# Hybrid attention and mLSTM block with a top-4 mixture of experts

A Trainium2 kernel in raw Bass, and a series of changes to it. Each change is traced through the code, then its result is given.

The kernel normalises 512 tokens, runs four mLSTM heads and four heads of attention groups, merges both with sigmoid gates, and then sends the tokens through 32 experts with four chosen per token. The sync engine streams weights into ring slots, the tensor engine multiplies and transposes into the eight-bank PSUM tensor `ps`, and the scalar and vector engines evacuate it and do the activations, masks and norms. GPSIMD builds tables, gathers token rows for each expert and scatters the weighted results. Semaphores with absolute counts order the engines, and the class `Chain` counts same-engine steps inside and outside loops. A branch under `many(...)` handles experts that get more than 128 tokens, in three further passes over all experts.

## The inputs

The reference program's inputs, by name, type and shape:

~~~text
x: float32 [1, 512, 1024]
positions: int32 [1, 512]
g_mix: float32 [1, 1024]
w_in: float32 [1, 1024, 10760]
conv_qk: float32 [1, 4, 2048]
b_if: float32 [1, 8]
g_mlstm_norm: float32 [1, 1024]
w_attn_out: float32 [1, 512, 1024]
w_mlstm_out: float32 [1, 1024, 1024]
w_mix_out: float32 [1, 1024, 1024]
g_ffn: float32 [1, 1024]
w_router: float32 [1, 1024, 32]
b_router: float32 [1, 32]
w_gate_up: float32 [1, 32, 1024, 2048]
b_gate_up: float32 [1, 32, 2048]
w_down: float32 [1, 32, 1024, 1024]
b_down: float32 [1, 32, 1024]
g_final: float32 [1024]
~~~

## The kernel

This version passes the check below. Parts that the changes do not touch are left out, as marked.

~~~python
from contextlib import ExitStack
import numpy as np
import concourse.bass as bass
from concourse import mybir
F32 = mybir.dt.float32
BF16 = mybir.dt.bfloat16
I32 = mybir.dt.int32
U32 = mybir.dt.uint32
ALU = mybir.AluOpType
ACT = mybir.ActivationFunctionType
AX = mybir.AxisListType
P = 128
BANK = 512
NEG = -1.0e30
RMS_EPS = 1e-5
LN_EPS = 1e-5
ROPE_THETA = 500000.0
WINDOW0 = 128
SWIGLU_LIMIT = 7.0
SWIGLU_ALPHA = 1.702
TOP_K = 4
ABSENT = 4096
DMA = 16
class Chain:
    def __init__(self, eng, sem):
        self.eng, self.sem, self.total, self.base, self.n = eng, sem, 0, 0, 0
    def begin(self, turn, per_turn):
        self.total += self.n
        self.per, self.base, self.n = per_turn, self.total + turn * per_turn, 0
    def end(self, turns):
        assert self.n == self.per, f"{self.n} steps in a turn, not {self.per}"
        self.total += turns * self.per
        self.base, self.n = self.total, 0
    def mark(self, ins):
        self.n += 1
        ins.then_inc(self.sem, 1)
    def settle(self):
        self.eng.wait_ge(self.sem, self.base + self.n)
    def step(self, ins):
        self.mark(ins)
        self.settle()
class Region:
    def __init__(self, nc, start, end):
        self.nc, self.at, self.end = nc, start, end
    def tensor(self, name, shape, dt=F32):
# ... lines 46 to 53 left out
def hybrid_block(nc, x, positions, g_mix, w_in, conv_qk, b_if, g_mlstm_norm, w_attn_out, w_mlstm_out, w_mix_out,
                 g_ffn, w_router, b_router, w_gate_up, b_gate_up, w_down, b_down, g_final, out):
    _, T, D = x.shape
    NT = T // P
    KD = D // P
    E = w_router.shape[2]
    F = w_down.shape[2]
    F2 = 2 * F
    H = 4
    G = 3
    DH = 128
    MDH = D // H
    QK_SCALE = float(DH) ** -0.5
    MK_SCALE = float(MDH) ** -0.5
    TAPS = conv_qk.shape[1]
    CT = 2 * D // P
    ROT = DH // 4
    HALF = ROT // 2
    AW = G * H * DH
    AQ, AK, AV = 0, AW, 2 * AW
    MQ = 3 * AW
    MK, MV, MO, MI = MQ + D, MQ + 2 * D, MQ + 3 * D, MQ + 4 * D
    MF = MI + H
    GA = MF + H
    GM = GA + D
    assert T == BANK and DH == P and MDH == 2 * P and w_in.shape[2] == GM + D and F == D and E == 32
    def chunked(w):
        return w.rearrange("(k p) n -> p k n", p=P)
# ... lines 82 to 86 left out
    xn_rows = nc.dram_tensor("xn_rows", (T, D), F32).ap()
    y_rows = nc.dram_tensor("y_rows", (T * TOP_K, D), F32).ap()
# ... lines 89 to 106 left out
    GMIX, GFFN, GMEM = TAPS * CT, TAPS * CT + KD, TAPS * CT + 2 * KD
    RING = 12 * F2 * 4
# ... lines 109 to 116 left out
    VN = MDH + 2
    vN = mem.tensor("vN", [P, NT, VN])
    wexp = mem.tensor("wexp", [P, NT, T])
    AT = mem.tensor("AT", [P, NT, T])
# ... lines 121 to 150 left out
    SC = T + 2 * P
# ... lines 152 to 215 left out
    with ctx:
        ps = ctx.enter_context(nc.psum_tensor("ps", [P, 8, BANK], F32))
        def sem(name):
            return ctx.enter_context(nc.semaphore(name))
# ... lines 220 to 245 left out
        dn_in = [sem(f"dn_in{s}") for s in range(KD // 2)]
        gu_used, dn_used, te_ready, sel_ready, meta_mm, meta_ready, gathered, xg_T, xT_ready, up_read, gt_ready, sg_ready2, act_ready, act_T, actT_ready, gcur_ready, y_ready, y_stored = (
            sem(n) for n in ("gu_used", "dn_used", "te_ready", "sel_ready", "meta_mm", "meta_ready", "gathered", "xg_T", "xT_ready",
                             "up_read", "gt_ready", "sg_ready2", "act_ready", "act_T", "actT_ready", "gcur_ready", "y_ready", "y_stored"))
        all_stored, gfin_in, f_sum, f_square, f_var, f_std, o_ready, o_stored = (
            sem(n) for n in ("all_stored", "gfin_in", "f_sum", "f_square", "f_var", "f_std", "o_ready", "o_stored"))
        pool_over, dve_over, act_over = sem("pool_over"), sem("dve_over"), sem("act_over")
        y_in = [sem(f"y_in{i}") for i in range(NT)]
        xn_stored = [sem(f"xn_stored{i}") for i in range(NT)]
        TABLES = ("ident", "wif", "ce", "rows", "raw", "vN", "amask", "cmask", "slots", "sel")
        made = {name: n + 1 for n, name in enumerate(TABLES)}
        N_MEM, N_ATT, N_MRG = 8, 3 * G, 8
        ATT0 = N_MEM * H
        MRG0 = ATT0 + N_ATT * H
        MIX0 = MRG0 + N_MRG * (KD // 2)
        def mem_cols(h):
            return [c + MDH * h + P * u for c in (MQ, MK, MV, MO) for u in range(2)]
        def att_cols(h):
            return [c + H * DH * g + DH * h for c in (AQ, AK, AV) for g in range(G)]
        def col(expr):
            return bass.ds(expr, P)
        yfin = guw[:].rearrange("p (i a) n -> p i (a n)", i=NT)
        gfin = dnw[:, 0, :]
        def many(eng):
            eng.wait_ge(flag_ready, 1)
            return eng.value_load(flag[0:1, 0:1], min_val=0, max_val=1)
        def extra(b, e):
            return (b - 1) * E + e
        block = ctx.enter_context(nc.Block())
        @block.sync
        def _(sp):
# ... lines 277 to 294 left out
            with sp.Fori(1, H) as h:
                for j, c in enumerate([sp.snap(c) for c in mem_cols(h)]):
                    sp.wait_ge(w_used, N_MEM * (h - 1) + j + 1)
                    nc.sync.dma_start(wring[:, j, :].rearrange("p (k n) -> p k n", n=P), w_in_v[:, :, col(c)]).then_inc(w_in_slot[j], DMA)
            nc.sync.dma_start(brt[:], b_router[0:1, :].to_broadcast([P, E])).then_inc(router_in, DMA)
            nc.sync.dma_start(wr[:], chunked(w_router[0])).then_inc(router_in, DMA)
            for j, c in enumerate(att_cols(0)):
# ... lines 302 to 320 left out
            merge_tiles(0, ATT0 + N_ATT * (H - 1))
            with sp.Fori(1, KD // 2) as b:
                merge_tiles(b, MRG0 + N_MRG * (b - 1))
            for k in range(KD):
                sp.wait_ge(w_used, MRG0 + N_MRG * (KD // 2 - 1) + k + 1)
                nc.sync.dma_start(wring[:, k, :], wmix_v[:, k, :]).then_inc(w_in_slot[k], DMA)
            sp.wait_ge(merged, KD)
            def load_gu(e, s):
                nc.sync.dma_start(guw[:, s, :], gu_v[:, bass.ds(e, 1), s, :].rearrange("p a n -> p (a n)")).then_inc(gu_in[s], DMA)
            def load_dn(e, s):
                nc.sync.dma_start(dnw[:, 2 * s:2 * s + 2, :],
                                  dn_v[:, bass.ds(e, 1), 2 * s:2 * s + 2, :].rearrange("p a k n -> p (a k) n")).then_inc(dn_in[s], DMA)
            def store_normed():
# ... lines 334 to 375 left out
        def _(pool):
            own = Chain(pool, pool_step)
            g = nc.gpsimd
            def table(name, ins):
                ins.then_inc(tables, 1)
                pool.wait_ge(tables, made[name])
# ... lines 382 to 399 left out
            own.step(g.memset(bsp[32:64], 0.0))
            pool.wait_ge(brow_in, 6 * DMA)
            hi, lo = slice(64, P), slice(96, P)
            own.step(g.tensor_copy(bsp[0:E], brow[0:E]))
# ... lines 404 to 407 left out
            g.tensor_copy(bsp[lo], brow[lo]).then_inc(bias_ready, 1)
            pool.wait_ge(bias_ready, 1)
            own.step(g.memset(amask[:, :, 0:T + P], 0.0))
            m0, m1, m2 = amask[:, :, 0:T], amask[:, :, T:T + P], amask[:, :, T + P:SC]
# ... lines 412 to 415 left out
            own.step(g.affine_select(out=m1, in_=m1, compare_op=ALU.is_ge, fill=NEG, base=0,
                                     pattern=[[0, NT], [-1, P]], channel_multiplier=1))
            pool.wait_ge(m4_ready, 1)
            table("amask", g.affine_select(out=m2, in_=m2, compare_op=ALU.is_ge, fill=NEG, base=0,
                                  pattern=[[0, NT], [-1, P]], channel_multiplier=1))
# ... lines 421 to 425 left out
            for q in (0, 64):
                own.step(g.affine_select(out=sel[q:q + E], in_=sel[q:q + E], compare_op=ALU.not_equal, fill=1.0, base=0,
                                         pattern=[[-1, E], [0, P]], channel_multiplier=1))
            table("sel", g.affine_select(out=sel[96:P], in_=sel[96:P], compare_op=ALU.not_equal, fill=1.0, base=0,
                                  pattern=[[-1, E], [0, P]], channel_multiplier=1))
            own.settle()
            pool.wait_ge(mix_mm, 2 * NT)
            own.step(g.memset(xg[:], 0.0))
            own.step(g.iota(iota_e[:], pattern=[[1, E]], base=0, channel_multiplier=0, allow_small_or_imprecise_dtypes=True))
            own.step(g.iota(iota_k[:], pattern=[[1, TOP_K]], base=0, channel_multiplier=0, allow_small_or_imprecise_dtypes=True))
            own.step(g.iota(tokf[:, 0, :], pattern=[[P, NT]], base=-ABSENT, channel_multiplier=1,
                            allow_small_or_imprecise_dtypes=True))
            own.step(g.iota(tokf[:, 1, :], pattern=[[TOP_K * P, NT]], base=-ABSENT, channel_multiplier=TOP_K,
# ... lines 439 to 443 left out
            g.affine_select(out=tri[:], in_=onesb[:], compare_op=ALU.is_gt, fill=0.0, base=0,
                            pattern=[[1, P]], channel_multiplier=-1).then_inc(late_tables, 1)
            pool.wait_ge(tbl_ready, 4)
            for i in range(NT):
                pool.wait_ge(xn_stored[i], DMA)
            def table_of(e, m):
                pool.wait_ge(meta_mm, m)
                g.tensor_copy(te[:], tbl[:, bass.ds(e, 1), :, :].rearrange("p a i v -> p (a i) v")).then_inc(te_ready, 1)
            def gather(e, m, xi):
                pool.wait_ge(meta_ready, 2 * (m + 1))
                pool.wait_ge(gathered, DMA * xi)
                pool.wait_ge(xg_T, 2 * xi)
                own.step(g.tensor_copy(gidx[:], idx_of[:, bass.ds(e, 1), 0]))
                g.tensor_tensor(pool_tick[:], pool_tick[:], pool_tick[:], ALU.mult)
                g.indirect_dma_start(out=xg[:], out_offset=None, in_=xn_rows,
                                     in_offset=bass.IndirectOffsetOnAxis(ap=gidx[:, 0:1], axis=0),
                                     bounds_check=T - 1, oob_is_err=False).then_inc(gathered, DMA)
            def scatter(e, gi):
                pool.wait_ge(y_ready, 2 * (gi + 1))
                pool.wait_ge(y_stored, DMA * gi)
                own.step(g.tensor_copy(sidx[:], idx_of[:, bass.ds(e, 1), 1]))
                g.tensor_tensor(pool_tick[:], pool_tick[:], pool_tick[:], ALU.mult)
                g.indirect_dma_start(out=y_rows, out_offset=bass.IndirectOffsetOnAxis(ap=sidx[:, 0:1], axis=0),
                                     in_=yw[:], in_offset=None,
                                     bounds_check=T * TOP_K - 1, oob_is_err=False).then_inc(y_stored, DMA)
# ... lines 469 to 476 left out
                table_of(e + 2, e + 2)
                scatter(e - 1, e - 1)
                own.end(E - 1)
            scatter(E - 1, E - 1)
            pool.wait_ge(y_stored, DMA * E)
            with pool.If(many(pool) > 0):
                common, own = own, Chain(pool, pool_over)
                with pool.Fori(1, NT) as b:
                    with pool.Fori(0, E) as e:
                        n = extra(b, e)
                        own.begin(n, 2)
                        table_of(e, E + 2 + n)
                        gather(e, E + 2 + n, E + 1 + n)
                        scatter(e, E + n)
                        pool.wait_ge(y_stored, DMA * (E + 1 + n))
                        own.end((NT - 1) * E)
                own = common
            g.engine_nop().then_inc(all_stored, 1)
        @block.tensor
        def _(pe):
            mm, tr = nc.tensor.matmul, nc.tensor.transpose
            pe.wait_ge(tables, made["ident"])
            pe.wait_ge(vec_in, 4 * DMA)
            tr(ps[:, 7, 0:88], vrow[:, :], ident[0:88, 0:88]).then_inc(vecT_done, 1)
            pe.wait_ge(tables, made["rows"])
            tr(ps[:, 6, 0:1], frow[0:1, 0, :], ident[0:1, 0:1])
            tr(ps[:, 6, 1:2], frow[0:1, 1, :], ident[0:1, 0:1]).then_inc(vecT_done, 1)
            def transpose_rows(ready, used, done, i):
                pe.wait_ge(ready, i + 1)
                for b in range(2):
                    if i >= 2:
                        pe.wait_ge(done, 2 * (i - 2) + b + 1)
                    for k in range(4):
                        last = tr(ps[:, 2 * (i % 2) + b, k * P:(k + 1) * P], xw[:, i % 2, (4 * b + k) * P:(4 * b + k + 1) * P], ident[:])
                    last.then_inc(used, 1)
# ... lines 512 to 518 left out
            def project(slot, uses, bank, rhs=xnT, nk=KD):
                pe.wait_ge(w_in_slot[slot], DMA * uses)
                for k in range(nk):
                    last = mm(ps[:, bank, :], wring[:, slot, k * P:(k + 1) * P], rhs[:, k, :], start=(k == 0), stop=(k == nk - 1))
                last.then_inc(w_used, 1)
# ... lines 524 to 579 left out
            def att_head(h):
                for j in range(N_ATT):
                    pe.wait_ge(proj_out, ATT0 + N_ATT * h + j - (1 if j else 0))
                    if j < 2:
                        pe.wait_ge(att_ready, NT * h)
                    project(j, h + 1 + (H if j < N_MEM else 0), j % 2)
                for g in range(G):
                    pe.wait_ge(proj_out, ATT0 + N_ATT * h + 2 * G + g + 1)
                    for i in range(NT):
                        src = avraw[:, g, i * P:(i + 1) * P] if g == 0 else avraw[:, g, i:T:NT]
                        last = tr(ps[:, (6, 7, 5)[g], i * P:(i + 1) * P], src, ident[:])
                    last.then_inc(av_T, 1)
                def scores(r):
                    b = 2 + 2 * (r % 2)
                    if r >= 2:
                        pe.wait_ge(smax_ready, NT * h + r - 1)
                    q = lambda g: qk[:, g, r:T:NT]
                    mm(ps[:, b, :], q(0), qk[:, G, :], start=True, stop=True)
                    mm(ps[:, b + 1, 0:P], q(1), qk[:, G + 1, r:T:NT], start=True, stop=True)
                    mm(ps[:, b + 1, P:2 * P], q(2), qk[:, G + 2, r:T:NT], start=True, stop=True).then_inc(s_mm, 1)
                pe.wait_ge(rot_ready, h + 1)
                scores(0)
                pe.wait_ge(vh_ready, G * (h + 1))
                scores(1)
                for r in range(NT):
                    pe.wait_ge(pr_ready, NT * h + r + 1)
                    pe.wait_ge(pT_dve, NT * h + r)
                    pe.wait_ge(pT_act, NT * h + r)
                    for m in range(6):
                        last = tr(ps[:, 6 + m // 4, (m % 4) * P:(m % 4 + 1) * P], pr[:, r % 2, m * P:(m + 1) * P], ident[:])
                        if m == 3:
                            last.then_inc(pr_T, 1)
                    last.then_inc(pr_T, 1)
                    if r + 2 < NT:
                        scores(r + 2)
                    pe.wait_ge(pT_act, NT * h + r + 1)
                    pe.wait_ge(pT_dve, NT * h + r + 1)
                    if r >= 2:
                        pe.wait_ge(att_ready, NT * h + r - 1)
                    for m in range(6):
                        v = vh[:, 0, m, :] if m < NT else vh[:, m - NT + 1, r, :]
                        last = mm(ps[:, r % 2, 0:P], v, pT[:, m, :], start=(m == 0), stop=(m == 5))
                    last.then_inc(pv_mm, 1)
            att_head(0)
            with pe.Fori(1, H) as h:
                att_head(h)
            def merge_step(b):
                for u in range(2):
                    for j, (rhs, nk) in enumerate(((xnT, KD), (xnT, KD), (attT, H), (memT, KD))):
                        if j < 2:
                            pe.wait_ge(sg_ready, 4 * b)
                        else:
                            pe.wait_ge(merged, 2 * b)
                        project(4 * u + j, 2 * H + b + 1, 4 * u + j, rhs, nk)
            pe.wait_ge(att_ready, NT * H)
            pe.wait_ge(mem_ready, 2 * H)
            merge_step(0)
            with pe.Fori(1, KD // 2) as b:
                merge_step(b)
            pe.wait_ge(merged, KD)
            for i in range(NT):
# ... lines 641 to 643 left out
                    for k in range(KD):
                        if i == 0 and n == 0:
                            pe.wait_ge(w_in_slot[k], DMA * (2 * H + KD // 2 + 1))
                        last = mm(ps[:, 4 + 2 * (i % 2) + n, :], mergedT[:, k, i * P:(i + 1) * P], wring[:, k, n * BANK:(n + 1) * BANK],
                                  start=(k == 0), stop=(k == KD - 1))
                    last.then_inc(mix_mm, 1)
            for i in range(NT):
                transpose_rows(hw_ready, hw_used, xn2T_ready, i)
            pe.wait_ge(router_in, 2 * DMA)
            for i in range(NT):
                pe.wait_ge(xn2T_ready, 2 * (i + 1))
                if i == 0:
                    pe.wait_ge(h_ready, 2 * NT)
# ... lines 657 to 669 left out
            def slots_of(m):
                pe.wait_ge(sel_ready, NT * (m + 1))
                for i in range(NT):
                    last = mm(ps[:, TB1, 0:4], sels[:, i, :], te[:, i, :], start=(i == 0), stop=(i == NT - 1))
                last.then_inc(meta_mm, 1)
            def rows_T(m, xi):
                pe.wait_ge(gathered, DMA * (xi + 1))
                for b, bank in enumerate((TB0, TB1)):
                    if b == 1:
                        pe.wait_ge(meta_ready, 2 * (m + 1))
                    for k in range(4):
                        last = tr(ps[:, bank, k * P:(k + 1) * P], xg[:, (4 * b + k) * P:(4 * b + k + 1) * P], ident[:])
                    last.then_inc(xg_T, 1)
            def gate_up(e, xi, gi):
                pe.wait_ge(xT_ready, 2 * (xi + 1))
                pe.wait_ge(up_read, gi)
                for n in range(4):
                    mm(ps[:, GUB + n, :], sel[:, bass.ds(e, 1), :].rearrange("p a s -> p (a s)"), bsp[:, n * BANK:(n + 1) * BANK],
                       start=True, stop=False)
                for k in range(KD):
                    pe.wait_ge(gu_in[k], DMA * (gi + 1))
                    for n in range(4):
                        last = mm(ps[:, GUB + n, :], xT[:, k, :], guw[:, k, n * BANK:(n + 1) * BANK], start=False, stop=(k == KD - 1))
                    last.then_inc(gu_used, 1)
            def down(e, gi):
                pe.wait_ge(actT_ready, 2 * (gi + 1))
                pe.wait_ge(y_ready, 2 * gi)
                for n in range(2):
                    mm(ps[:, DNB + n, :], sel[:, bass.ds(e, 1), :].rearrange("p a s -> p (a s)"),
                       bsp[:, F2 + n * BANK:F2 + (n + 1) * BANK], start=True, stop=False)
                for k in range(KD):
                    if k % 2 == 0:
                        pe.wait_ge(dn_in[k // 2], DMA * (gi + 1))
                    for n in range(2):
                        last = mm(ps[:, DNB + n, :], actT[:, k, :], dnw[:, k, n * BANK:(n + 1) * BANK], start=False, stop=(k == KD - 1))
                    if k % 2:
                        last.then_inc(dn_used, 1)
            def act_rows_T(gi, xi):
                pe.wait_ge(act_ready, gi + 1)
                pe.wait_ge(xT_ready, 2 * (xi + 1))
                for b, bank in enumerate((TB0, TB1)):
                    for k in range(4):
                        last = tr(ps[:, bank, k * P:(k + 1) * P], act[:, (4 * b + k) * P:(4 * b + k + 1) * P], ident[:])
                    last.then_inc(act_T, 1)
# ... lines 714 to 717 left out
            slots_of(1)
            gate_up(0, 0, 0)
            pe.wait_ge(meta_ready, 4)
            slots_of(2)
            rows_T(2, 1)
            act_rows_T(0, 1)
            with pe.Fori(1, E) as e:
                gate_up(e, e, e)
                pe.wait_ge(actT_ready, 2 * e)
                slots_of(e + 2)
                rows_T(e + 2, e + 1)
                down(e - 1, e - 1)
                act_rows_T(e, e + 1)
            down(E - 1, E - 1)
            with pe.If(many(pe) > 0):
                with pe.Fori(1, NT) as b:
                    with pe.Fori(0, E) as e:
                        n = extra(b, e)
                        slots_of(E + 2 + n)
                        rows_T(E + 2 + n, E + 1 + n)
# ... lines 738 to 741 left out
        def _(sc):
# ... lines 743 to 762 left out
            def mem_head(h, first=False):
                sc.wait_ge(conv_ready, 4 * h)
                for j in range(4):
                    sc.wait_ge(w_used, N_MEM * h + j + 1)
                    nc.scalar.copy(raw[:, j, TAPS - 1:], ps[:, j % 2, :]).then_inc(proj_out, 1)
                if first:
                    sc.wait_ge(gate_cols, 1)
                    a(expE[:], ceT[:, :, 32:32 + H], ACT.Exp).then_inc(gate_cols, 1)
                    sc.wait_ge(sines_done, 1)
                    for n in range(H):
                        sc.wait_ge(nmb_mm, n + 1)
                        nc.scalar.copy(nmb[:, n, :], ps[:, 6 + n % 2, :]).then_inc(nmb_ready, 1)
                for u in range(2):
                    sc.wait_ge(w_used, N_MEM * h + 4 + u + 1)
                    sc.wait_ge(mv_T, 2 * h)
                    nc.scalar.copy(mvraw[:, u, :], ps[:, u, :]).then_inc(proj_out, 1)
                sc.wait_ge(conv_ready, 4 * (h + 1))
                sc.wait_ge(at_mm, NT * h)
                a(qkf[:], cv[:], ACT.Silu).then_inc(qk_ready, 1)
                for u in range(2):
                    sc.wait_ge(w_used, N_MEM * h + 6 + u + 1)
                    sc.wait_ge(mem_ready, 2 * h)
                    a(sgo[:, u, :], ps[:, u, :], ACT.Sigmoid).then_inc(proj_out, 1)
                sc.wait_ge(cols_ready, 3 * (h + 1))
                sc.wait_ge(at_ready, NT * h)
                for j in range(NT):
                    a(wexp[:, j, j * P:(j + 1) * P], nmd[:, j * P:(j + 1) * P], ACT.Exp, bias=ch[:, j:j + 1]).then_inc(wexp_ready, 1)
                    if j < NT - 1:
                        a(wexp[:, j, (j + 1) * P:T], nmb[:, bass.ds(h, 1), (j + 1) * P:T].rearrange("p a t -> p (a t)"),
                          ACT.Exp, bias=ch[:, j:j + 1]).then_inc(wexp_ready, 1)
                for b in range(2):
                    sc.wait_ge(mv_T, 2 * h + b + 1)
                    sc.wait_ge(num_mm, NT * h)
                    nc.scalar.copy(vN[:, 2 * b:2 * b + 2, 0:MDH], ps[:, 2 + b, :].rearrange("p (i c) -> p i c", i=2)).then_inc(vN_ready, 1)
                sc.wait_ge(hvar_ready, h + 1)
                a(mrs[:, 0, :], mrs[:, 0, :], ACT.Sqrt).then_inc(hstd_ready, 1)
            mem_head(0, first=True)
            with sc.Fori(1, H) as h:
                mem_head(h)
            def att_head(h):
                for j in range(2 * G):
                    sc.wait_ge(w_used, ATT0 + N_ATT * h + j + 1)
                    nc.scalar.copy(qk[:, j, :], ps[:, j % 2, :]).then_inc(proj_out, 1)
                for g in range(G):
                    sc.wait_ge(w_used, ATT0 + N_ATT * h + 2 * G + g + 1)
                    nc.scalar.copy(avraw[:, g, :], ps[:, g % 2, :]).then_inc(proj_out, 1)
                for g in range(G):
                    sc.wait_ge(av_T, G * h + g + 1)
                    nc.scalar.copy(vh[:, g, :, :].rearrange("p i c -> p (i c)"), ps[:, (6, 7, 5)[g], :]).then_inc(vh_ready, 1)
                def weights(r):
                    sc.wait_ge(smax_ready, NT * h + r + 1)
                    a(pr[:, r % 2, :], sm[:, r % 2, :], ACT.Exp, bias=smax[:, r % 2, 1:2], scale=QK_SCALE,
                      accum_out=smax[:, r % 2, 2:3]).then_inc(exp_ready, 1)
                weights(0)
                for r in range(NT):
                    if r + 1 < NT:
                        weights(r + 1)
                    sc.wait_ge(pr_T, 2 * (NT * h + r) + 1)
                    nc.scalar.copy(pT[:, 0:4, :].rearrange("p m c -> p (m c)"), ps[:, 6, :]).then_inc(pT_act, 1)
            att_head(0)
            with sc.Fori(1, H) as h:
                att_head(h)
            def merge_step(b):
                for u in range(2):
                    for j in range(2):
                        sc.wait_ge(w_used, MRG0 + N_MRG * b + 4 * u + j + 1)
                        sc.wait_ge(merged, 2 * b)
                        a(sgm[:, u, j, :], ps[:, 4 * u + j, :], ACT.Sigmoid).then_inc(sg_ready, 1)
            sc.wait_ge(att_ready, NT * H)
            merge_step(0)
            with sc.Fori(1, KD // 2) as b:
                merge_step(b)
            for i in range(NT):
                if i:
                    sc.wait_ge(h_square, i)
                squares(i, h_ready, 2 * (i + 1), 1, h_square)
            std(1, h_var, h_std)
            sc.wait_ge(top_ready, 1)
            a(gk[:], gk[:], ACT.Exp).then_inc(gk_ready, 1)
            def sigmoid(gi):
                sc.wait_ge(gt_ready, gi + 1)
                a(sg[:], gt[:], ACT.Sigmoid, scale=SWIGLU_ALPHA).then_inc(sg_ready2, 1)
            def weighted(e, gi):
                sc.wait_ge(y_ready, 2 * gi)
                own.step(nc.scalar.copy(gcur[:], gate_of[:, bass.ds(e, 1)]))
                sc.wait_ge(dn_used, (KD // 2) * (gi + 1))
                sc.wait_ge(y_stored, DMA * gi)
                for n in range(2):
                    nc.scalar.mul(yw[:, n * BANK:(n + 1) * BANK], ps[:, 4 + n, :], gcur[:, 0:1]).then_inc(y_ready, 1)
            def act_rows(gi):
                for b, bank in enumerate((7, 6)):
                    sc.wait_ge(act_T, 2 * gi + b + 1)
                    nc.scalar.copy(actT[:, 4 * b:4 * b + 4, :].rearrange("p k c -> p (k c)"), ps[:, bank, :]).then_inc(actT_ready, 1)
            sigmoid(0)
# ... lines 857 to 859 left out
                sigmoid(e)
                weighted(e - 1, e - 1)
                act_rows(e)
                own.end(E - 1)
            weighted(E - 1, E - 1)
            with sc.If(many(sc) > 0):
                common, own = own, Chain(sc, act_over)
                with sc.Fori(1, NT) as b:
                    with sc.Fori(0, E) as e:
                        n = extra(b, e)
                        own.begin(n, 1)
                        sigmoid(E + n)
                        act_rows(E + n)
                        weighted(e, E + n)
                        own.end((NT - 1) * E)
                own = common
            for i in range(NT):
                if i:
                    sc.wait_ge(f_square, i)
                squares(i, f_sum, i + 1, 2, f_square)
            std(2, f_var, f_std)
        @block.vector
        def _(dve):
# ... lines 883 to 885 left out
            def variance(n, ready, done):
                dve.wait_ge(ready, NT)
                ts(ssq[:, n, :], ssq[:, n, :], 1.0 / D, RMS_EPS, ALU.mult, ALU.add).then_inc(done, 1)
            def scaled_chunks(count, gain, ready, at):
                for b in range(2):
                    dve.wait_ge(count[0], count[1] + b + 1)
                    bank, dst = at(b)
                    tt(dst, ps[:, bank, :].rearrange("p (k c) -> p k c", k=4),
                       vecT[:, gain + 4 * b:gain + 4 * b + 4].unsqueeze(2).to_broadcast([P, 4, P]), ALU.mult).then_inc(ready, 1)
            dve.wait_ge(vecT_done, 2)
            own.mark(v.tensor_copy(vecT[:], ps[:, 7, 0:88]))
            own.mark(v.tensor_copy(fcol[:], ps[:, 6, 0:2]))
            own.settle()
            variance(0, x_square, x_var)
            dve.wait_ge(x_std, 1)
            own.step(v.reciprocal(rstd[:, 0, :], ssq[:, 0, :]))
            for i in range(NT):
                if i >= 2:
                    dve.wait_ge(xw_used, 2 * (i - 1))
                ts(xw[:, i % 2, :], hres[:, i, :], rstd[:, 0, i:i + 1], None, ALU.mult).then_inc(xw_ready, 1)
                if i:
                    scaled_chunks((xw_used, 2 * (i - 1)), GMIX, xnT_ready,
# ... lines 908 to 910 left out
            TWO_PI = 2.0 * float(np.pi)
# ... lines 912 to 914 left out
            MAGIC = 1.5 * 2 ** 23
            TOP = 3.1415925
# ... lines 917 to 919 left out
            for n, (shift, offset) in enumerate(((0.25, float(np.pi) / 2), (0.0, 0.0))):
# ... lines 921 to 927 left out
                own.step(ts(a1, a1, offset, TOP, ALU.add, ALU.min))
                ts(a1, a1, -TOP, None, ALU.max).then_inc(angle_ready, 1)
            R = slice(0, H)
            R2 = slice(32, 32 + H)
# ... lines 932 to 938 left out
            own.step(v.tensor_tensor_scan(gat[R, 2, :], ones_row[:], gat[R, 1, :], 0.0, ALU.mult, ALU.add))
            dve.wait_ge(tables, made["ce"])
            own.step(tt(ce[R, :], gat[R, 0, :], gat[R, 2, :], ALU.subtract))
            own.step(v.tensor_tensor_scan(gat[R, 0, :], ones_row[:], ce[R, :], 0.0, ALU.mult, ALU.max))
            stt(ce[R2, :], gat[R, 2, :], -1.0, gat[R, 0, :], ALU.mult, ALU.subtract).then_inc(gate_rows, 1)
            ts(gat[R, 1, :], gat[R, 0, :], -1.0, None, ALU.mult).then_inc(gate_rows, 1)
            dve.wait_ge(sines_ready, 2)
            ts(rsin[:], rsin[:], fcol[0:ROT, 1:2], None, ALU.mult).then_inc(sines_done, 1)
            dve.wait_ge(m4_made, 1)
            own.step(ts(m4[:], m4[:], 3, None, ALU.bitwise_and))
            ts(amask[:, :, T + P:SC], m4[:].unsqueeze(1).to_broadcast([P, NT, P]), NEG, None, ALU.mult).then_inc(m4_ready, 1)
            WEXPS = 2 * NT - 1
            def mem_head(h, first=False):
                dve.wait_ge(wexp_ready, WEXPS * h)
                dve.wait_ge(mem_ready, 2 * h)
                cols = vecT[:, 0:GMIX].rearrange("p (t c) -> p t c", t=TAPS)
                own.mark(v.tensor_copy(cwh[:, :, 0:2], cols[:, :, bass.ds(2 * h, 2)]))
                own.mark(v.tensor_copy(cwh[:, :, 2:4], cols[:, :, bass.ds(KD + 2 * h, 2)]))
                own.mark(v.tensor_copy(gmh[:], vecT[:, bass.ds(GMEM + 2 * h, 2)]))
                own.settle()
                dve.wait_ge(qk_ready, h)
# ... lines 960 to 968 left out
                if first:
# ... lines 970 to 972 left out
                    dve.wait_ge(nmb_ready, H)
                    dve.wait_ge(tables, made["cmask"])
                v.tensor_copy(ch[:], ceT[:, :, bass.ds(h, 1)].rearrange("p i a -> p (i a)")).then_inc(cols_ready, 1)
                v.tensor_copy(eh[:], expE[:, :, bass.ds(h, 1)].rearrange("p i a -> p (i a)")).then_inc(cols_ready, 1)
                tt(nmd[:].rearrange("p (i t) -> p i t", i=NT), nmb[:, bass.ds(h, 1), :].rearrange("p a (i t) -> p (a i) t", i=NT),
                   cmask[:].unsqueeze(1).to_broadcast([P, NT, P]), ALU.add).then_inc(cols_ready, 1)
                dve.wait_ge(cols_ready, 3 * (h + 1))
                dve.wait_ge(wexp_ready, WEXPS * (h + 1))
# ... lines 981 to 984 left out
                for i in range(NT):
# ... lines 986 to 989 left out
                    own.step(v.reciprocal(den[:, 1, i:i + 1], den[:, 0, i:i + 1]))
                    ts(hh[:, i, :], num[:, 0:MDH], den[:, 1, i:i + 1], None, ALU.mult).then_inc(num_out, 1)
                    dve.wait_ge(num_out, NT * h + i + 1)
                    own.mark(v.bn_stats(bst[:, i, :], hh[:, i, :]))
# ... lines 994 to 997 left out
                own.settle()
                ts(mrs[:, 0, :], mv[:, :, 1], LN_EPS, None, ALU.add).then_inc(hvar_ready, 1)
                dve.wait_ge(hstd_ready, h + 1)
                own.step(v.reciprocal(mrs[:, 1, :], mrs[:, 0, :]))
# ... lines 1002 to 1004 left out
                for c in range(2):
                    stt(memT[:, bass.ds(2 * h + c, 1), :].rearrange("p a t -> p (a t)"), ps[:, 2 + c, :], gmh[:, c:c + 1], sgo[:, c, :],
                        ALU.mult, ALU.mult).then_inc(mem_ready, 1)
            own.begin(0, 36)
            mem_head(0, first=True)
# ... lines 1010 to 1013 left out
                own.end(H - 1)
            def att_head(h):
                dve.wait_ge(proj_out, ATT0 + N_ATT * h + 2 * G)
                swap = [(i + HALF) % ROT for i in range(ROT)]
                rows = qk[0:ROT, :, :]
                flat = lambda t: t.rearrange("p g t -> p (g t)")
                v.memset(tick[:], 0.0)
                own.step(v.stream_shuffle(flat(rs[:]), flat(rows), swap))
                own.mark(tt(rs[:], rs[:], rsin[:].unsqueeze(1).to_broadcast([ROT, 2 * G, T]), ALU.mult))
                own.step(tt(rows, rows, rcos[:].unsqueeze(1).to_broadcast([ROT, 2 * G, T]), ALU.mult))
                tt(rows, rows, rs[:], ALU.add).then_inc(rot_ready, 1)
                def masked(r):
                    dve.wait_ge(s_mm, NT * h + r + 1)
                    b = 2 + 2 * (r % 2)
                    v.memset(tick[:], 0.0)
                    own.step(v.tensor_tensor_reduce(out=sm[:, r % 2, :], in0=ps[:, b:b + 2, :].rearrange("p b t -> p (b t)")[:, 0:SC],
                                                    in1=amask[:, r, :], scale=1.0, scalar=NEG, op0=ALU.add, op1=ALU.max,
                                                    accum_out=smax[:, r % 2, 0:1]))
                    ts(smax[:, r % 2, 1:2], smax[:, r % 2, 0:1], -QK_SCALE, None, ALU.mult).then_inc(smax_ready, 1)
                def weights(r):
                    dve.wait_ge(exp_ready, NT * h + r + 1)
                    own.step(v.reciprocal(smax[:, r % 2, 3:4], smax[:, r % 2, 2:3]))
                    ts(pr[:, r % 2, :], pr[:, r % 2, :], smax[:, r % 2, 3:4], None, ALU.mult).then_inc(pr_ready, 1)
                masked(0)
                masked(1)
                weights(0)
                for r in range(NT):
                    if r + 2 < NT:
                        masked(r + 2)
                    dve.wait_ge(pr_T, 2 * (NT * h + r + 1))
                    v.tensor_copy(pT[:, 4:6, :].rearrange("p m c -> p (m c)"), ps[:, 7, 0:2 * P]).then_inc(pT_dve, 1)
                    if r + 1 < NT:
                        weights(r + 1)
                    dve.wait_ge(pv_mm, NT * h + r + 1)
                    v.tensor_copy(attT[:, bass.ds(h, 1), r:T:NT].rearrange("p a t -> p (a t)"), ps[:, r % 2, 0:P]).then_inc(att_ready, 1)
            dve.wait_ge(tables, made["amask"])
            own.begin(0, 11)
            att_head(0)
            own.end(1)
            with dve.Fori(1, H) as h:
                own.begin(h - 1, 11)
                att_head(h)
                own.end(H - 1)
            def merge_step(b):
                for u in range(2):
                    for j in range(2):
                        dve.wait_ge(w_used, MRG0 + N_MRG * b + 4 * u + 2 + j + 1)
                        dve.wait_ge(sg_ready, 4 * b + 2 * u + j + 1)
                        own.mark(tt(mgt[:, u, j, :], ps[:, 4 * u + 2 + j, :], sgm[:, u, j, :], ALU.mult))
                    own.settle()
                    tt(mergedT[:, bass.ds(2 * b + u, 1), :].rearrange("p a t -> p (a t)"), mgt[:, u, 0, :], mgt[:, u, 1, :],
                       ALU.add).then_inc(merged, 1)
# ... lines 1066 to 1071 left out
                own.end(KD // 2 - 1)
            for i in range(NT):
                for n in range(2):
                    dve.wait_ge(mix_mm, 2 * i + n + 1)
                    hn = hres[:, i, n * BANK:(n + 1) * BANK]
                    tt(hn, hn, ps[:, 4 + 2 * (i % 2) + n, :], ALU.add).then_inc(h_ready, 1)
            variance(1, h_square, h_var)
            dve.wait_ge(h_std, 1)
            own.step(v.reciprocal(rstd[:, 1, :], ssq[:, 1, :]))
            for i in range(NT):
                if i >= 2:
                    dve.wait_ge(hw_used, 2 * (i - 1))
                    dve.wait_ge(xn_stored[i - 2], DMA)
                ts(xw[:, i % 2, :], hres[:, i, :], rstd[:, 1, i:i + 1], None, ALU.mult).then_inc(hw_ready, 1)
                if i:
                    scaled_chunks((hw_used, 2 * (i - 1)), GFFN, xn2T_ready,
# ... lines 1088 to 1096 left out
            own.mark(v.tensor_copy(i8f[:], i8[:]))
            tt(gk[:], v8[:, :, 0:TOP_K], v8[:, :, 0:1].to_broadcast([P, NT, TOP_K]), ALU.subtract).then_inc(top_ready, 1)
            own.settle()
            dve.wait_ge(late_tables, 1)
# ... lines 1101 to 1131 left out
            def selected(e, m):
                dve.wait_ge(meta_mm, m + 1)
                ts(idx_of[:, bass.ds(e, 1), :].rearrange("p a c -> p (a c)"), ps[:, 6, 1:3], float(ABSENT), None, ALU.add).then_inc(meta_ready, 1)
                v.tensor_copy(gate_of[:, bass.ds(e, 1)], ps[:, 6, 3:4]).then_inc(meta_ready, 1)
            def rows(xi):
                scaled_chunks((xg_T, 2 * xi), GFFN, xT_ready, lambda b: ((7, 6)[b], xT[:, 4 * b:4 * b + 4, :]))
            def swiglu(gi):
                dve.wait_ge(gu_used, KD * (gi + 1))
                hg = ps[:, 0:4, :].rearrange("p b (n c) -> p c (b n)", c=2)
                ts(gt[:], hg[:, 0, :], SWIGLU_LIMIT, None, ALU.min).then_inc(gt_ready, 1)
                ts(up[:], hg[:, 1, :], SWIGLU_LIMIT, -SWIGLU_LIMIT, ALU.min, ALU.max).then_inc(up_read, 1)
                dve.wait_ge(sg_ready2, gi + 1)
                own.step(tt(gt[:], gt[:], sg[:], ALU.mult))
                dve.wait_ge(act_T, 2 * gi)
                stt(act[:], up[:], 1.0, gt[:], ALU.add, ALU.mult).then_inc(act_ready, 1)
            own.begin(0, 1)
# ... lines 1148 to 1159 left out
                select(e + 2, iota_slot)
                selected(e + 2, e + 2)
                rows(e + 1)
                swiglu(e)
                own.end(E - 1)
            with dve.If(many(dve) > 0):
                common, own = own, Chain(dve, dve_over)
                v.tensor_copy(slot_b[:], iota_slot[:]).then_inc(slot_ready, 1)
                with dve.Fori(1, NT) as b:
                    dve.wait_ge(slot_ready, b)
                    ts(slot_b[:], slot_b[:], float(P), None, ALU.add).then_inc(slot_ready, 1)
                    dve.wait_ge(slot_ready, b + 1)
                    v.memset(tick[:], 0.0)
                    with dve.Fori(0, E) as e:
                        n = extra(b, e)
                        own.begin(n, 1)
                        select(E + 2 + n, slot_b)
                        selected(e, E + 2 + n)
                        rows(E + 1 + n)
                        swiglu(E + n)
                        own.end((NT - 1) * E)
                own = common
            for i in range(NT):
                dve.wait_ge(y_in[i], DMA)
                y = yfin[:, i, :]
                own.mark(tt(y[:, 0:D], y[:, 0:D], y[:, D:2 * D], ALU.add))
                own.step(tt(y[:, 2 * D:3 * D], y[:, 2 * D:3 * D], y[:, 3 * D:4 * D], ALU.add))
                own.mark(tt(hres[:, i, :], hres[:, i, :], y[:, 0:D], ALU.add))
# ... lines 1188 to 1195 left out
_INS = ['x', 'positions', 'g_mix', 'w_in', 'conv_qk', 'b_if', 'g_mlstm_norm', 'w_attn_out', 'w_mlstm_out', 'w_mix_out', 'g_ffn',
        'w_router', 'b_router', 'w_gate_up', 'b_gate_up', 'w_down', 'b_down', 'g_final']
def kernel(**inputs):
# ... lines 1199 to 1202 left out
    for name in _INS:
        a = np.ascontiguousarray(inputs[name])
        arrays[f"in_{name}"] = a
        args.append(nc.dram_tensor(f"in_{name}", a.shape, mybir.dt.from_np(a.dtype), kind="ExternalInput").ap())
    shape = arrays["in_x"].shape
    args.append(nc.dram_tensor("out_0", shape, F32, kind="ExternalOutput").ap())
# ... lines 1209 to 1212 left out
~~~

## The check

Each version is built for the chip and then run in the instruction-level simulator with its race detector on. The run must end, and the outputs must be finite and agree with the reference within bounds. A version can fail by a data race (a PSUM bank conflict among them), a semaphore race, a deadlock, NaN or inf, wrong values, a read of memory that it has not written, or a refusal by the build. The simulator fills memory that was never written with NaN and refuses most reads of bytes that still belong to an earlier tile.

## Change 1, to the kernel above

This one passes the check and is taken as given; a later change starts from it.

~~~diff
--- before.py
+++ after.py
@@ -863,7 +863,6 @@
                 own.end(E - 1)
             weighted(E - 1, E - 1)
             with sc.If(many(sc) > 0):
-                common, own = own, Chain(sc, act_over)
                 with sc.Fori(1, NT) as b:
                     with sc.Fori(0, E) as e:
                         n = extra(b, e)
@@ -872,7 +871,6 @@
                         act_rows(E + n)
                         weighted(e, E + n)
                         own.end((NT - 1) * E)
-                own = common
             for i in range(NT):
                 if i:
                     sc.wait_ge(f_square, i)
@@ -895,7 +893,10 @@
             dve.wait_ge(vecT_done, 2)
             own.mark(v.tensor_copy(vecT[:], ps[:, 7, 0:88]))
             own.mark(v.tensor_copy(fcol[:], ps[:, 6, 0:2]))
+            dve.wait_ge(m4_made, 1)
+            own.mark(ts(m4[:], m4[:], 3, None, ALU.bitwise_and))
             own.settle()
+            ts(amask[:, :, T + P:SC], m4[:].unsqueeze(1).to_broadcast([P, NT, P]), NEG, None, ALU.mult).then_inc(m4_ready, 1)
             variance(0, x_square, x_var)
             dve.wait_ge(x_std, 1)
             own.step(v.reciprocal(rstd[:, 0, :], ssq[:, 0, :]))
@@ -944,9 +945,6 @@
             ts(gat[R, 1, :], gat[R, 0, :], -1.0, None, ALU.mult).then_inc(gate_rows, 1)
             dve.wait_ge(sines_ready, 2)
             ts(rsin[:], rsin[:], fcol[0:ROT, 1:2], None, ALU.mult).then_inc(sines_done, 1)
-            dve.wait_ge(m4_made, 1)
-            own.step(ts(m4[:], m4[:], 3, None, ALU.bitwise_and))
-            ts(amask[:, :, T + P:SC], m4[:].unsqueeze(1).to_broadcast([P, NT, P]), NEG, None, ALU.mult).then_inc(m4_ready, 1)
             WEXPS = 2 * NT - 1
             def mem_head(h, first=False):
                 dve.wait_ge(wexp_ready, WEXPS * h)
~~~

## Change 2, on top of change 1

~~~diff
--- before.py
+++ after.py
@@ -21,6 +21,7 @@
 TOP_K = 4
 ABSENT = 4096
 DMA = 16
+STOP = 9
 class Chain:
     def __init__(self, eng, sem):
         self.eng, self.sem, self.total, self.base, self.n = eng, sem, 0, 0, 0
@@ -324,6 +325,8 @@
             for k in range(KD):
                 sp.wait_ge(w_used, MRG0 + N_MRG * (KD // 2 - 1) + k + 1)
                 nc.sync.dma_start(wring[:, k, :], wmix_v[:, k, :]).then_inc(w_in_slot[k], DMA)
+            if STOP < 5:
+                return
             sp.wait_ge(merged, KD)
             def load_gu(e, s):
                 nc.sync.dma_start(guw[:, s, :], gu_v[:, bass.ds(e, 1), s, :].rearrange("p a n -> p (a n)")).then_inc(gu_in[s], DMA)
@@ -429,6 +432,8 @@
             table("sel", g.affine_select(out=sel[96:P], in_=sel[96:P], compare_op=ALU.not_equal, fill=1.0, base=0,
                                   pattern=[[-1, E], [0, P]], channel_multiplier=1))
             own.settle()
+            if STOP < 5:
+                return
             pool.wait_ge(mix_mm, 2 * NT)
             own.step(g.memset(xg[:], 0.0))
             own.step(g.iota(iota_e[:], pattern=[[1, E]], base=0, channel_multiplier=0, allow_small_or_imprecise_dtypes=True))
@@ -620,9 +625,10 @@
                         v = vh[:, 0, m, :] if m < NT else vh[:, m - NT + 1, r, :]
                         last = mm(ps[:, r % 2, 0:P], v, pT[:, m, :], start=(m == 0), stop=(m == 5))
                     last.then_inc(pv_mm, 1)
-            att_head(0)
-            with pe.Fori(1, H) as h:
-                att_head(h)
+            if STOP >= 3:
+                att_head(0)
+                with pe.Fori(1, H) as h:
+                    att_head(h)
             def merge_step(b):
                 for u in range(2):
                     for j, (rhs, nk) in enumerate(((xnT, KD), (xnT, KD), (attT, H), (memT, KD))):
@@ -631,6 +637,8 @@
                         else:
                             pe.wait_ge(merged, 2 * b)
                         project(4 * u + j, 2 * H + b + 1, 4 * u + j, rhs, nk)
+            if STOP < 4:
+                return
             pe.wait_ge(att_ready, NT * H)
             pe.wait_ge(mem_ready, 2 * H)
             merge_step(0)
@@ -647,6 +655,8 @@
                         last = mm(ps[:, 4 + 2 * (i % 2) + n, :], mergedT[:, k, i * P:(i + 1) * P], wring[:, k, n * BANK:(n + 1) * BANK],
                                   start=(k == 0), stop=(k == KD - 1))
                     last.then_inc(mix_mm, 1)
+            if STOP < 5:
+                return
             for i in range(NT):
                 transpose_rows(hw_ready, hw_used, xn2T_ready, i)
             pe.wait_ge(router_in, 2 * DMA)
@@ -819,9 +829,12 @@
                         weights(r + 1)
                     sc.wait_ge(pr_T, 2 * (NT * h + r) + 1)
                     nc.scalar.copy(pT[:, 0:4, :].rearrange("p m c -> p (m c)"), ps[:, 6, :]).then_inc(pT_act, 1)
-            att_head(0)
-            with sc.Fori(1, H) as h:
-                att_head(h)
+            if STOP >= 3:
+                att_head(0)
+                with sc.Fori(1, H) as h:
+                    att_head(h)
+            if STOP < 4:
+                return
             def merge_step(b):
                 for u in range(2):
                     for j in range(2):
@@ -832,6 +845,8 @@
             merge_step(0)
             with sc.Fori(1, KD // 2) as b:
                 merge_step(b)
+            if STOP < 5:
+                return
             for i in range(NT):
                 if i:
                     sc.wait_ge(h_square, i)
@@ -863,6 +878,7 @@
                 own.end(E - 1)
             weighted(E - 1, E - 1)
             with sc.If(many(sc) > 0):
+                common, own = own, Chain(sc, act_over)
                 with sc.Fori(1, NT) as b:
                     with sc.Fori(0, E) as e:
                         n = extra(b, e)
@@ -948,7 +964,6 @@
             WEXPS = 2 * NT - 1
             def mem_head(h, first=False):
                 dve.wait_ge(wexp_ready, WEXPS * h)
-                dve.wait_ge(mem_ready, 2 * h)
                 cols = vecT[:, 0:GMIX].rearrange("p (t c) -> p t c", t=TAPS)
                 own.mark(v.tensor_copy(cwh[:, :, 0:2], cols[:, :, bass.ds(2 * h, 2)]))
                 own.mark(v.tensor_copy(cwh[:, :, 2:4], cols[:, :, bass.ds(KD + 2 * h, 2)]))
@@ -1015,7 +1030,6 @@
                 swap = [(i + HALF) % ROT for i in range(ROT)]
                 rows = qk[0:ROT, :, :]
                 flat = lambda t: t.rearrange("p g t -> p (g t)")
-                v.memset(tick[:], 0.0)
                 own.step(v.stream_shuffle(flat(rs[:]), flat(rows), swap))
                 own.mark(tt(rs[:], rs[:], rsin[:].unsqueeze(1).to_broadcast([ROT, 2 * G, T]), ALU.mult))
                 own.step(tt(rows, rows, rcos[:].unsqueeze(1).to_broadcast([ROT, 2 * G, T]), ALU.mult))
@@ -1044,14 +1058,17 @@
                         weights(r + 1)
                     dve.wait_ge(pv_mm, NT * h + r + 1)
                     v.tensor_copy(attT[:, bass.ds(h, 1), r:T:NT].rearrange("p a t -> p (a t)"), ps[:, r % 2, 0:P]).then_inc(att_ready, 1)
-            dve.wait_ge(tables, made["amask"])
-            own.begin(0, 11)
-            att_head(0)
-            own.end(1)
-            with dve.Fori(1, H) as h:
-                own.begin(h - 1, 11)
-                att_head(h)
-                own.end(H - 1)
+            if STOP >= 3:
+                dve.wait_ge(tables, made["amask"])
+                own.begin(0, 11)
+                att_head(0)
+                own.end(1)
+                with dve.Fori(1, H) as h:
+                    own.begin(h - 1, 11)
+                    att_head(h)
+                    own.end(H - 1)
+            if STOP < 4:
+                return
             def merge_step(b):
                 for u in range(2):
                     for j in range(2):
@@ -1073,6 +1090,8 @@
                     dve.wait_ge(mix_mm, 2 * i + n + 1)
                     hn = hres[:, i, n * BANK:(n + 1) * BANK]
                     tt(hn, hn, ps[:, 4 + 2 * (i % 2) + n, :], ALU.add).then_inc(h_ready, 1)
+            if STOP < 5:
+                return
             variance(1, h_square, h_var)
             dve.wait_ge(h_std, 1)
             own.step(v.reciprocal(rstd[:, 1, :], ssq[:, 1, :]))
~~~

The change adds `STOP` guards, gives the scalar overflow branch an `act_over` chain again, and removes the vector engine's `mem_ready` wait in `mem_head` and the `tick` memset before `stream_shuffle`. Two things are to be checked: whether the previous head's reads of `gmh` are complete before `mem_head` rewrites it, and whether `stream_shuffle` still reads `qk` only after the `proj_out` wait.

`mem_head` ends with two `stt` calls into `memT`. Each reads one column of `gmh` and raises `mem_ready` by 1. The next head soon issues `own.mark(v.tensor_copy(gmh[:], ...))`, which overwrites both columns. For h = 1 the removed line asked for `mem_ready` 2, exactly these two reads. The wait left there, `dve.wait_ge(wexp_ready, WEXPS * h)`, asks for 7: head 0's seven `ACT.Exp` calls into `wexp`, which the scalar engine issues behind a `mem_ready` target of 0. The `stt` calls do not count on the chain, and its `own.settle()` stands after the write. Head 1 therefore writes `gmh` with head 0's first `stt` read, of column 0, unproven.

`stream_shuffle` still follows the wait for `proj_out` 32 + 9h + 6, which covers the six `qk` copies, so the second place holds.

The Trainium skill's VectorE page measures stale data for a read after a write; for this write after a read, on an in-order queue, it records no harm on a chip. What is broken is the check's rule: a data race on `gmh`.

Verdict: it fails with a data race.

Result: the version failed with a data race.

~~~text
RaceCondition: Single-core race (core 0)
WRITE(gmh_81) without proper synchronization with prior op READ(gmh_81) which is DVE instruction #104, but this WRITE is only synchronized with DVE instructions through #103.
Prior Instruction I-3366 : DVE TensorScalarPtr wait:S[hn_T]>=1 out=[dt.float32@memT_65_set:[[4096, 128], [1, 512]]] in=[dt.float32@ps_set+1024:[[4096, 128], [1, 512]], dt.float32@gmh_81_set:[[2, 128], [1, 1]], dt.float32@sgo_74_set:[[1024, 128], [1, 512]]] op0=AluOpType.mult reverse0=False op1=AluOpType.mult reverse1=False apply_transpose=False is_tensor_scalar_addr=False is_scalar_tensor_tensor=True is_tensor_tensor_scan=False negate_second_output=False  update:S[mem_ready]++1
[cut]
~~~

## Change 3, to the kernel above

~~~diff
--- before.py
+++ after.py
@@ -480,7 +480,6 @@
             scatter(E - 1, E - 1)
             pool.wait_ge(y_stored, DMA * E)
             with pool.If(many(pool) > 0):
-                common, own = own, Chain(pool, pool_over)
                 with pool.Fori(1, NT) as b:
                     with pool.Fori(0, E) as e:
                         n = extra(b, e)
@@ -490,7 +489,6 @@
                         scatter(e, E + n)
                         pool.wait_ge(y_stored, DMA * (E + 1 + n))
                         own.end((NT - 1) * E)
-                own = common
             g.engine_nop().then_inc(all_stored, 1)
         @block.tensor
         def _(pe):
~~~

The change removes the separate `pool_over` chain from the GPSIMD overflow branch, so its steps count on the common `own` chain. Two things are to be checked: whether the targets that `own.begin(n, 2)` sets in the nested loops continue from the count `pool_step` holds after `scatter(E - 1, E - 1)`, and whether no GPSIMD wait after the `If` depends on steps that only a taken branch makes.

`own.mark` adds one to `n` and one to the semaphore, and `begin` folds `n` into `total`. `scatter(E - 1, E - 1)` makes one step after the main loop, so `own.begin(n, 2)` starts from a `total` that includes it. `extra(b, e)` runs from 0 to 95 over three passes of 32 experts. Each turn has one `own.step` in `gather` and one in `scatter`, so `per` = 2 is met, and their targets are `total` + 2n + 1 and `total` + 2n + 2. These are the values that `pool_step` takes in turn n of a taken branch, so the targets continue without a gap.

`own.end((NT - 1) * E)` adds 96 × 2 = 192 to `total` while building, whether or not the branch runs. When it is skipped, `pool_step` stays 192 below `total`. The one statement left on GPSIMD is `g.engine_nop().then_inc(all_stored, 1)`, after which `@block.tensor` opens. It settles nothing on `own` and raises a semaphore of its own, so the gap of 192 meets no wait. The program ends on either path.

Verdict: it passes the check.

Result: the version passed the check.

## Change 4, to the kernel above

This one passes the check and is taken as given; later changes start from it.

~~~diff
--- before.py
+++ after.py
@@ -21,6 +21,7 @@
 TOP_K = 4
 ABSENT = 4096
 DMA = 16
+STOP = 9
 class Chain:
     def __init__(self, eng, sem):
         self.eng, self.sem, self.total, self.base, self.n = eng, sem, 0, 0, 0
@@ -324,6 +325,8 @@
             for k in range(KD):
                 sp.wait_ge(w_used, MRG0 + N_MRG * (KD // 2 - 1) + k + 1)
                 nc.sync.dma_start(wring[:, k, :], wmix_v[:, k, :]).then_inc(w_in_slot[k], DMA)
+            if STOP < 5:
+                return
             sp.wait_ge(merged, KD)
             def load_gu(e, s):
                 nc.sync.dma_start(guw[:, s, :], gu_v[:, bass.ds(e, 1), s, :].rearrange("p a n -> p (a n)")).then_inc(gu_in[s], DMA)
@@ -429,6 +432,8 @@
             table("sel", g.affine_select(out=sel[96:P], in_=sel[96:P], compare_op=ALU.not_equal, fill=1.0, base=0,
                                   pattern=[[-1, E], [0, P]], channel_multiplier=1))
             own.settle()
+            if STOP < 5:
+                return
             pool.wait_ge(mix_mm, 2 * NT)
             own.step(g.memset(xg[:], 0.0))
             own.step(g.iota(iota_e[:], pattern=[[1, E]], base=0, channel_multiplier=0, allow_small_or_imprecise_dtypes=True))
@@ -620,9 +625,10 @@
                         v = vh[:, 0, m, :] if m < NT else vh[:, m - NT + 1, r, :]
                         last = mm(ps[:, r % 2, 0:P], v, pT[:, m, :], start=(m == 0), stop=(m == 5))
                     last.then_inc(pv_mm, 1)
-            att_head(0)
-            with pe.Fori(1, H) as h:
-                att_head(h)
+            if STOP >= 3:
+                att_head(0)
+                with pe.Fori(1, H) as h:
+                    att_head(h)
             def merge_step(b):
                 for u in range(2):
                     for j, (rhs, nk) in enumerate(((xnT, KD), (xnT, KD), (attT, H), (memT, KD))):
@@ -631,6 +637,8 @@
                         else:
                             pe.wait_ge(merged, 2 * b)
                         project(4 * u + j, 2 * H + b + 1, 4 * u + j, rhs, nk)
+            if STOP < 4:
+                return
             pe.wait_ge(att_ready, NT * H)
             pe.wait_ge(mem_ready, 2 * H)
             merge_step(0)
@@ -647,6 +655,8 @@
                         last = mm(ps[:, 4 + 2 * (i % 2) + n, :], mergedT[:, k, i * P:(i + 1) * P], wring[:, k, n * BANK:(n + 1) * BANK],
                                   start=(k == 0), stop=(k == KD - 1))
                     last.then_inc(mix_mm, 1)
+            if STOP < 5:
+                return
             for i in range(NT):
                 transpose_rows(hw_ready, hw_used, xn2T_ready, i)
             pe.wait_ge(router_in, 2 * DMA)
@@ -819,9 +829,12 @@
                         weights(r + 1)
                     sc.wait_ge(pr_T, 2 * (NT * h + r) + 1)
                     nc.scalar.copy(pT[:, 0:4, :].rearrange("p m c -> p (m c)"), ps[:, 6, :]).then_inc(pT_act, 1)
-            att_head(0)
-            with sc.Fori(1, H) as h:
-                att_head(h)
+            if STOP >= 3:
+                att_head(0)
+                with sc.Fori(1, H) as h:
+                    att_head(h)
+            if STOP < 4:
+                return
             def merge_step(b):
                 for u in range(2):
                     for j in range(2):
@@ -832,6 +845,8 @@
             merge_step(0)
             with sc.Fori(1, KD // 2) as b:
                 merge_step(b)
+            if STOP < 5:
+                return
             for i in range(NT):
                 if i:
                     sc.wait_ge(h_square, i)
@@ -1046,14 +1061,17 @@
                         weights(r + 1)
                     dve.wait_ge(pv_mm, NT * h + r + 1)
                     v.tensor_copy(attT[:, bass.ds(h, 1), r:T:NT].rearrange("p a t -> p (a t)"), ps[:, r % 2, 0:P]).then_inc(att_ready, 1)
-            dve.wait_ge(tables, made["amask"])
-            own.begin(0, 11)
-            att_head(0)
-            own.end(1)
-            with dve.Fori(1, H) as h:
-                own.begin(h - 1, 11)
-                att_head(h)
-                own.end(H - 1)
+            if STOP >= 3:
+                dve.wait_ge(tables, made["amask"])
+                own.begin(0, 11)
+                att_head(0)
+                own.end(1)
+                with dve.Fori(1, H) as h:
+                    own.begin(h - 1, 11)
+                    att_head(h)
+                    own.end(H - 1)
+            if STOP < 4:
+                return
             def merge_step(b):
                 for u in range(2):
                     for j in range(2):
@@ -1075,6 +1093,8 @@
                     dve.wait_ge(mix_mm, 2 * i + n + 1)
                     hn = hres[:, i, n * BANK:(n + 1) * BANK]
                     tt(hn, hn, ps[:, 4 + 2 * (i % 2) + n, :], ALU.add).then_inc(h_ready, 1)
+            if STOP < 5:
+                return
             variance(1, h_square, h_var)
             dve.wait_ge(h_std, 1)
             own.step(v.reciprocal(rstd[:, 1, :], ssq[:, 1, :]))
~~~

## Change 5, on top of change 4

~~~diff
--- before.py
+++ after.py
@@ -250,7 +250,6 @@
                              "up_read", "gt_ready", "sg_ready2", "act_ready", "act_T", "actT_ready", "gcur_ready", "y_ready", "y_stored"))
         all_stored, gfin_in, f_sum, f_square, f_var, f_std, o_ready, o_stored = (
             sem(n) for n in ("all_stored", "gfin_in", "f_sum", "f_square", "f_var", "f_std", "o_ready", "o_stored"))
-        pool_over, dve_over, act_over = sem("pool_over"), sem("dve_over"), sem("act_over")
         y_in = [sem(f"y_in{i}") for i in range(NT)]
         xn_stored = [sem(f"xn_stored{i}") for i in range(NT)]
         TABLES = ("ident", "wif", "ce", "rows", "raw", "vN", "amask", "cmask", "slots", "sel")
@@ -325,8 +324,6 @@
             for k in range(KD):
                 sp.wait_ge(w_used, MRG0 + N_MRG * (KD // 2 - 1) + k + 1)
                 nc.sync.dma_start(wring[:, k, :], wmix_v[:, k, :]).then_inc(w_in_slot[k], DMA)
-            if STOP < 5:
-                return
             sp.wait_ge(merged, KD)
             def load_gu(e, s):
                 nc.sync.dma_start(guw[:, s, :], gu_v[:, bass.ds(e, 1), s, :].rearrange("p a n -> p (a n)")).then_inc(gu_in[s], DMA)
@@ -432,8 +429,6 @@
             table("sel", g.affine_select(out=sel[96:P], in_=sel[96:P], compare_op=ALU.not_equal, fill=1.0, base=0,
                                   pattern=[[-1, E], [0, P]], channel_multiplier=1))
             own.settle()
-            if STOP < 5:
-                return
             pool.wait_ge(mix_mm, 2 * NT)
             own.step(g.memset(xg[:], 0.0))
             own.step(g.iota(iota_e[:], pattern=[[1, E]], base=0, channel_multiplier=0, allow_small_or_imprecise_dtypes=True))
@@ -485,7 +480,6 @@
             scatter(E - 1, E - 1)
             pool.wait_ge(y_stored, DMA * E)
             with pool.If(many(pool) > 0):
-                common, own = own, Chain(pool, pool_over)
                 with pool.Fori(1, NT) as b:
                     with pool.Fori(0, E) as e:
                         n = extra(b, e)
@@ -495,7 +489,6 @@
                         scatter(e, E + n)
                         pool.wait_ge(y_stored, DMA * (E + 1 + n))
                         own.end((NT - 1) * E)
-                own = common
             g.engine_nop().then_inc(all_stored, 1)
         @block.tensor
         def _(pe):
@@ -625,10 +618,9 @@
                         v = vh[:, 0, m, :] if m < NT else vh[:, m - NT + 1, r, :]
                         last = mm(ps[:, r % 2, 0:P], v, pT[:, m, :], start=(m == 0), stop=(m == 5))
                     last.then_inc(pv_mm, 1)
-            if STOP >= 3:
-                att_head(0)
-                with pe.Fori(1, H) as h:
-                    att_head(h)
+            att_head(0)
+            with pe.Fori(1, H) as h:
+                att_head(h)
             def merge_step(b):
                 for u in range(2):
                     for j, (rhs, nk) in enumerate(((xnT, KD), (xnT, KD), (attT, H), (memT, KD))):
@@ -637,8 +629,6 @@
                         else:
                             pe.wait_ge(merged, 2 * b)
                         project(4 * u + j, 2 * H + b + 1, 4 * u + j, rhs, nk)
-            if STOP < 4:
-                return
             pe.wait_ge(att_ready, NT * H)
             pe.wait_ge(mem_ready, 2 * H)
             merge_step(0)
@@ -858,7 +848,6 @@
                 sc.wait_ge(gt_ready, gi + 1)
                 a(sg[:], gt[:], ACT.Sigmoid, scale=SWIGLU_ALPHA).then_inc(sg_ready2, 1)
             def weighted(e, gi):
-                sc.wait_ge(y_ready, 2 * gi)
                 own.step(nc.scalar.copy(gcur[:], gate_of[:, bass.ds(e, 1)]))
                 sc.wait_ge(dn_used, (KD // 2) * (gi + 1))
                 sc.wait_ge(y_stored, DMA * gi)
@@ -878,7 +867,6 @@
                 own.end(E - 1)
             weighted(E - 1, E - 1)
             with sc.If(many(sc) > 0):
-                common, own = own, Chain(sc, act_over)
                 with sc.Fori(1, NT) as b:
                     with sc.Fori(0, E) as e:
                         n = extra(b, e)
@@ -887,7 +875,6 @@
                         act_rows(E + n)
                         weighted(e, E + n)
                         own.end((NT - 1) * E)
-                own = common
             for i in range(NT):
                 if i:
                     sc.wait_ge(f_square, i)
@@ -1183,7 +1170,6 @@
                 swiglu(e)
                 own.end(E - 1)
             with dve.If(many(dve) > 0):
-                common, own = own, Chain(dve, dve_over)
                 v.tensor_copy(slot_b[:], iota_slot[:]).then_inc(slot_ready, 1)
                 with dve.Fori(1, NT) as b:
                     dve.wait_ge(slot_ready, b)
@@ -1198,7 +1184,6 @@
                         rows(E + 1 + n)
                         swiglu(E + n)
                         own.end((NT - 1) * E)
-                own = common
             for i in range(NT):
                 dve.wait_ge(y_in[i], DMA)
                 y = yfin[:, i, :]
~~~

The change removes some `STOP` guards, the three overflow chains with their semaphores, and the `y_ready` wait at the head of `weighted`. Two things are to be checked: whether the scalar engine's earlier `mul` reads of `gcur` are complete before `weighted` rewrites it, and whether the vector engine's `own` waits after the `If` have targets that are reached when the branch is skipped.

In `weighted`, a copy writes `gcur`, then two `nc.scalar.mul` calls read it and raise `y_ready`. The last loop turn runs `weighted(30, 30)`, which brings `y_ready` to 62, then `act_rows(31)`. `weighted(E - 1, E - 1)` follows and rewrites `gcur`; the removed wait asked for 62 there. Between them stand only waits for `act_T` 63 and 64. These come from `act_rows_T(31, 32)`, behind `down(30, 30)`, which asks for `y_ready` 60. GPSIMD asks for 62 in `scatter(30, 30)`, after its last common gather. `dn_used` 128 is awaited below the copy. Nothing proves that the bank 5 `mul` has read `gcur`: a data race. The Trainium skill's PSUM page makes ScalarE's queue strict FIFO, so the check's rule breaks, with no harm shown on a chip.

On the vector engine, `own.end((NT - 1) * E)` now adds 96 to the common chain. When the branch is skipped, the next `own.step` waits 96 short, a second fault that deadlocks. The race comes first: the scalar engine's write needs only vector work ahead of that `If`.

Verdict: it fails with a data race.

Result: the version failed with a data race.

~~~text
RaceCondition: Single-core race (core 0)
WRITE(gcur_133) without proper synchronization with prior op READ(gcur_133) which is Activation instruction #379, but this WRITE is only synchronized with Activation instructions through #377.
Prior Instruction I-3062 : ACT Activation out=[dt.float32@yw_127_set+512:[[1024, 128], [1, 512]]] in=[dt.float32@ps_set+2560:[[4096, 128], [1, 512]], 0, dt.float32@gcur_133_set:[[1, 128], [1, 1]], 0] func=ActivationFunctionType.Identity  update:S[y_ready]++1
Current Instruction I-3075 : ACT TensorCopy out=[dt.float32@gcur_133_set:[[1, 128], [1, 1]]] in=[dt.float32@gate_of_131_set+31:[[34, 128], [1, 1]]]  update:S[act_step]++1
~~~
